# A change to a kernel

A Trainium2 kernel in Tile. Each change is traced through the code before it is run; then its result is given, and at the end why.

## The inputs

From the reference program:

~~~python
D_MODEL = 2048
BATCH = 1
SEQ = 256
DEPTH = 1
GDN_HEADS = D_MODEL // 256
GDN_HEAD_DIM = 128
GDN_WIDTH = GDN_HEADS * GDN_HEAD_DIM
CONV_WIDTH = 4
CHUNK = 64
DSA_HEADS = D_MODEL // 256
DSA_HEAD_DIM = 128
DSA_WIDTH = DSA_HEADS * DSA_HEAD_DIM
IDX_HEADS = D_MODEL // 256
IDX_HEAD_DIM = 64
TOPK_MAX = 256
Q_BLOCK = 128
REL_BUCKETS = 32
REL_MAX_DIST = 128
D_FF = -(-8 * D_MODEL // (3 * 256)) * 256
DEEPNORM_ALPHA = (2 * DEPTH) ** 0.25
DEEPNORM_BETA = (8 * DEPTH) ** -0.25
LN_EPS = 1e-5
RMS_EPS = 1e-6
SPLIT_SIZES = (
    3 * GDN_WIDTH,
    GDN_HEADS,
    GDN_HEADS,
    GDN_WIDTH,
    DSA_WIDTH, DSA_WIDTH, DSA_WIDTH,
    IDX_HEADS * IDX_HEAD_DIM,
    IDX_HEAD_DIM,
    IDX_HEADS,
    D_MODEL,
    D_MODEL,
)
D_IN = sum(SPLIT_SIZES)
kernel_name = 'hybrid_gdn_dsa_deepnorm_block'
_drawn_inputs = setup_inputs
def setup_inputs(seed: int = 0) -> dict:
    key = jax.random.key(seed)
    ks = jax.random.split(key, 16)
    f32 = jnp.float32
    def nrm(k, shape, scale):
        return jax.random.normal(k, shape, f32) * scale
    x = nrm(ks[0], (BATCH, SEQ, D_MODEL), 1.0)
    rel_bias = nrm(ks[1], (REL_BUCKETS, DSA_HEADS), 0.5)
    w_in = nrm(ks[2], (DEPTH, D_MODEL, D_IN), D_MODEL ** -0.5)
    conv_w = nrm(ks[3], (DEPTH, CONV_WIDTH, 3 * GDN_WIDTH), CONV_WIDTH ** -0.5)
    a_log = jnp.log(jax.random.uniform(ks[4], (DEPTH, GDN_HEADS), f32, 1.0, 16.0))
    dt = jnp.exp(jax.random.uniform(ks[5], (DEPTH, GDN_HEADS), f32, math.log(1e-3), math.log(1e-1)))
    dt_bias = dt + jnp.log(-jnp.expm1(-dt))
    gdn_norm_w = 1.0 + nrm(ks[6], (DEPTH, GDN_HEAD_DIM), 0.02)
    w_branch_a = nrm(ks[7], (DEPTH, GDN_WIDTH, D_MODEL), GDN_WIDTH ** -0.5)
    w_branch_b = nrm(ks[8], (DEPTH, DSA_WIDTH, D_MODEL), DSA_WIDTH ** -0.5)
    w_out = nrm(ks[9], (DEPTH, D_MODEL, D_MODEL), DEEPNORM_BETA * D_MODEL ** -0.5)
    ln1_g = 1.0 + nrm(ks[10], (DEPTH, D_MODEL), 0.02)
    ln1_b = nrm(ks[11], (DEPTH, D_MODEL), 0.02)
    w_ffn_in = nrm(ks[12], (DEPTH, D_MODEL, 2 * D_FF), D_MODEL ** -0.5)
    w_ffn_out = nrm(ks[13], (DEPTH, D_FF, D_MODEL), DEEPNORM_BETA * D_FF ** -0.5)
    ln2_g = 1.0 + nrm(ks[14], (DEPTH, D_MODEL), 0.02)
    ln2_b = nrm(ks[15], (DEPTH, D_MODEL), 0.02)
    return {'x': x, 'rel_bias': rel_bias, 'w_in': w_in, 'conv_w': conv_w, 'a_log': a_log,
            'dt_bias': dt_bias, 'gdn_norm_w': gdn_norm_w, 'w_branch_a': w_branch_a,
            'w_branch_b': w_branch_b, 'w_out': w_out, 'ln1_g': ln1_g, 'ln1_b': ln1_b,
            'w_ffn_in': w_ffn_in, 'w_ffn_out': w_ffn_out, 'ln2_g': ln2_g, 'ln2_b': ln2_b}
def setup_inputs(seed=0):
    import zlib
    import numpy as np
    out = dict(_drawn_inputs(seed))
    spreads = {}
    factors = {'gdn_norm_w': 23.3,
     'ln1_g': 2.751,
     'ln1_b': 2.789,
     'ln2_g': 21.509,
     'ln2_b': 21.274,
     'rel_bias': 6.121}
    for name, (base, spread) in spreads.items():
        noise = np.random.default_rng([zlib.crc32(name.encode()), seed]).standard_normal(out[name].shape)
        drawn = base * np.exp(spread * noise) if base else spread * noise
        out[name] = __import__('jax').numpy.asarray(drawn.astype(out[name].dtype))
    for name, factor in factors.items():
        out[name] = (out[name] * factor).astype(out[name].dtype)
    return out
~~~

## The kernel

This version passes the check below. Parts that the changes do not touch are left out, as marked.

~~~python
import math
from contextlib import ExitStack
import concourse.bass as bass
import concourse.tile as tile
from concourse import mybir
from concourse._compat import with_exitstack
F32 = mybir.dt.float32
F32R = mybir.dt.float32r
U32 = mybir.dt.uint32
AF = mybir.ActivationFunctionType
OP = mybir.AluOpType
AX = mybir.AxisListType
PSUM = bass.MemoryType.PSUM
DRAM = bass.MemoryType.DRAM
P = 128
S = 256
D = 2048
KT = D // P
H = 8
NTB = S // P
D_FF = 5632
FT = D_FF // P
ALPHA = 2.0 ** 0.25
LN_EPS = 1e-5
RMS_EPS = 1e-6
HD_SCALE = 128 ** -0.5
BIG = 1e30
TAKEN = -3e38
TOPK = 64
LEAD = 70
LN1_AHEAD = ((20, 20, 20), (38, 32, 22))
X1T_WAIT = ((5, 1, 1, 1), (6, 1, 2, 2))
# ... lines 33 to 42 stand in the diff
OUT_AT = (8, 9, 10)
LN2_LOAD = (5, 7, 9, 11)
FETCH = (6, 8, 11, 14, 15, 18)
HELD = 4
N_WARM = 9
C_ID, C_TRI, C_ONE, C_M1, C_M2, C_M3, C_LV, C_SH = 0, 128, 256, 384, 512, 640, 768, 960
C_N = 1088
@with_exitstack
def block_kernel(ctx: ExitStack, tc: tile.TileContext, xT, x, cpack, onehot, relb, convw, alog, dtb, gnw,
                 ws, wws, win, wz, wgt, wba, wbb, woa, wob, wfi, wfg, wfo, ln1g, ln1b, ln2g, ln2b, out):
    nc = tc.nc
    cst = ctx.enter_context(tc.tile_pool(name="cst", bufs=1, side="left"))
    wp = ctx.enter_context(tc.tile_pool(name="wp", bufs=4, side="left"))
    sm = ctx.enter_context(tc.tile_pool(name="sm", bufs=1, side="left"))
    acc = ctx.enter_context(tc.tile_pool(name="acc", bufs=4, space=PSUM))
    aux = ctx.enter_context(tc.tile_pool(name="aux", bufs=4, space=PSUM))
    dr = ctx.enter_context(tc.tile_pool(name="dr", bufs=1, space=DRAM))
    def ps_aux():
        return aux.tile([P, 512], F32, name="aux", tag="aux")
    def ps_acc():
# ... lines 63 to 65 left out
    def chunk(src, pool=None, lead=LEAD):
        n = src.shape[1]
        pool = pool or wp
        with tc.high_priority(offset=lead):
            raw = wp.tile([P, n], F32, name="raw", tag="raw")
            nc.sync.dma_start(raw, src)
            hi = pool.tile([P, n], F32R, name="hi", tag="hi")
            nc.scalar.copy(hi, raw)
            lo = pool.tile([P, n], F32R, name="lo", tag="lo")
            nc.vector.tensor_sub(lo, raw, hi.bitcast(F32))
        return hi, lo
# ... lines 77 to 79 left out
    def start(gen, at_once=False):
        chains.append([gen, clock[0] + (next(gen) if at_once else 0)])
# ... lines 82 to 96 left out
    def event(name):
        done[name] = clock[0]
# ... lines 99 to 101 left out
    def ws_mm(pss, hi, lo, k0, kn, rh, rl, ncol):
        per = hi.shape[1] // (ncol * P)
        hv = hi.rearrange("p (k c) -> p k c", k=per)
        lv = lo.rearrange("p (k c) -> p k c", k=per)
        for kk in range(per):
            k = k0 + kk
            for c in range(ncol):
                o = pss[c // 2][:, (c % 2) * S:(c % 2 + 1) * S]
# ... lines 110 to 116 left out
    def group_ws(srcs):
        pss = [ps_acc(), ps_acc()]
        for ci, src in enumerate(srcs):
            hi, lo = chunk(src)
            hv = hi.rearrange("p (k c) -> p k c", k=4)
            lv = lo.rearrange("p (k c) -> p k c", k=4)
            for kk in range(4):
# ... lines 124 to 128 left out
                for c in range(2):
                    nc.tensor.matmul(pss[c][:, :S], lv[:, kk, cs[c]], xh[:, k, :], start=False, stop=(k == KT - 1),
# ... lines 131 to 133 left out
    def join(dst, ps):
        t = p1.tile([P, S], F32, name="half2", tag="half2", bufs=2)
        nc.scalar.copy(t, ps[:, S:])
        nc.vector.tensor_add(dst, ps[:, :S], t)
    def xs_mm(ps, hi, lo, ci, n, lh, ll, tb):
        hv = hi.rearrange("p (k c) -> p k c", k=2)
        lv = lo.rearrange("p (k c) -> p k c", k=2)
# ... lines 141 to 147 left out
    def block_xs(srcs, lh, ll, ps=ps_acc):
        pss = [ps(), ps()]
        for ci, src in enumerate(srcs):
            hi, lo = chunk(src)
            for tb in range(NTB):
                xs_mm(pss[tb], hi, lo, ci, len(srcs), lh, ll, tb)
            tick()
        return pss
    def block_xs_stag(srcs, lh, ll, extra, after):
        pss = [ps_acc(), ps_acc()]
        n = len(srcs)
        held = []
        for ci, src in enumerate(srcs):
            hi, lo = chunk(src, extra if n - 8 <= ci < n - 4 else None)
            xs_mm(pss[0], hi, lo, ci, n, lh, ll, 0)
            if ci < n - 8:
                xs_mm(pss[1], hi, lo, ci, n, lh, ll, 1)
            else:
                held.append((ci, hi, lo))
            tick()
        after(0, pss[0])
        for ci, hi, lo in held:
            xs_mm(pss[1], hi, lo, ci, n, lh, ll, 1)
            tick()
        after(1, pss[1])
    def split(hi, lo, src):
        nc.scalar.copy(hi, src)
        nc.vector.tensor_sub(lo, src, hi.bitcast(F32))
    def bc(ap, shape):
        return ap.to_broadcast(shape)
    def mm3(o, sh, sl, hi, lo, first, last):
        nc.tensor.matmul(o, sh, hi, start=first, stop=False)
        nc.tensor.matmul(o, sh, lo, start=False, stop=False)
        nc.tensor.matmul(o, sl, hi, start=False, stop=last)
    def pair_chunks(src, q, pool=None):
        return [chunk(src[2 * q + j], pool) for j in range(2)]
    def plain(bank, cks, sh, sl, q, j, n, tb, last, first=False):
        k = 2 * q + (j + n) % 2
        ts = slice(tb * P, tb * P + P)
        hi, lo = cks[j]
        cs = slice(n * 512, (n + 1) * 512)
        mm3(bank[2 * tb + n], sh[:, k, ts], sl[:, k, ts], hi[:, cs], lo[:, cs], first and j == 0, last and j == 1)
    def plain_pair(bank, src, sh, sl, q, first, last):
        cks = pair_chunks(src, q)
        for j in range(2):
            for n in range(2):
# ... lines 194 to 223 stand in the diff
        mm3(bank[1], *form(3), *b22, False, False)
        mm3(bank[0], sh[:, kb, t0], sl[:, kb, t0], *b21, False, False)
        tick()
        mm3(wbank[3], *form(0), *t1, first, last)
        mm3(wbank[2], *form(2), *t3, first, last)
        mm3(wbank[1], *form(1), *t2, first, last)
        mm3(bank[2], sh[:, kb, t1s], sl[:, kb, t1s], *t4, False, False)
        tick()
    def forms(g, a1, a2, b1, b2):
        nc.vector.tensor_sub(g[0], a2, b2)
# ... lines 234 to 243 left out
    X2 = [xpool.tile([P, KT // 4, 2, S], F32R, name=f"X2_{i}") for i in range(4)]
    XH = [t[:, :, 0] for t in X2]
    XL = [t[:, :, 1] for t in X2]
    class KV:
        def __init__(self, tiles):
            self.t = tiles
# ... lines 250 to 253 left out
    rp = ctx.enter_context(tc.tile_pool(name="rp", bufs=1, side="left", reuse_waits="tile"))
    ph1 = ExitStack()
    p1 = ph1.enter_context(tc.tile_pool(name="p1", bufs=1, side="left"))
    def T(name, shape, dtype=F32, tag=None):
        return p1.tile(shape, dtype, name=name, tag=tag or name)
    s_kT, s_qT = (rp.tile([P, H, S], F32, name=n, tag=f"x1_{tb}") for tb, n in enumerate(("s_kT", "s_qT")))
    s_vT = T("s_vT", [P, H, S])
    s_rv = T("s_rv", [P, NTB, H, P])
    s_mn = T("s_mn", [P, NTB, H, P])
    s_u = T("s_u", [P, NTB * H, P])
    s_t = T("s_t", [P, NTB * H, P])
    s_in = T("s_in", [P, NTB, H, P])
    s_bm = T("s_bm", [P, H, S])
# ... lines 267 to 274 stand in the diff
    alog_t = T("alog", [P, H])
    dtb_t = T("dtb", [P, H])
    cw = T("cw", [P, 24, 4])
    gnw_t = T("gnw", [P, 1])
    oneh = s_e.rearrange("p a h d -> p (a h d)")
    def C(o, n=P, p=P):
        return cp[:p, o - P:o - P + n]
    def t16(name):
        return T(name, [P, NTB, H])
    bidx = [0]
# ... lines 285 to 293 left out
            start(chain(c, group_ws([wws[b, k] for k in range(4)]), ev if c else None, *args))
    def join_chain(c, pss, ev, dst, free=None):
        if free:
            yield free
        for i, ps in enumerate(pss):
            join(dst[:, c + i], ps)
        if ev:
            event(ev)
    def need(*names):
        for n in names:
# ... lines 304 to 311 stand in the diff
    nc.vector.memset(s_bm[:, 0], 0.0)
    a = ps_aux()
    for _ in range(N_WARM):
        nc.tensor.matmul(a[:, :P], s_bm[:, 0, :P], s_bm[:, 0, P:], start=True, stop=True)
    pk = ps_aux()
    pss = [ps_acc(), ps_acc()]
    srcs = w_in_block()
    for i in range(8):
        k0 = 2 * i
        parts = [srcs[i]] if i > 2 else [srcs[i][:, :512], srcs[i][:, 512:]]
        for j, src in enumerate(parts):
            k, n = k0 + j, 2 // len(parts)
# ... lines 324 to 326 left out
            hi, lo = chunk(src, lead=0)
            ws_mm(pss, hi, lo, k0 + j, KT, xh, xl, 4)
        if i % 2:
            ww = slice((i - 1) * 256, (i + 1) * 256)
            nc.sync.dma_start(wsr[:, ww], ws[i // 2])
            split(wsh[:, ww], wsl[:, ww], wsr[:, ww])
            ws_mm([pk], wsh[:, ww], wsl[:, ww], k0 - 2, KT, xh, xl, 1)
        if i == 5:
            nc.sync.dma_start(ident, cpack[:, C_ID:C_ID + P])
            nc.sync.dma_start(cp, cpack[:, P:])
            for dst, src in ((cw, convw), (alog_t, alog), (dtb_t, dtb), (oneh[:32, :384], onehot),
                             (oneh[:32, 384:392], relb), (gnw_t, gnw)):
                nc.sync.dma_start(dst, src)
    smT = T("smT", [P, S])
    nc.scalar.copy(smT, pk[:, :S])
    kiT = T("kiT", [P, S])
    smt = T("smt", [P, NTB, 24])
    tab = T("tab", [H, 384])
    d_tab = dr.tile([16, H, 384], F32, name="d_tab")
    gc, egc, beta = t16("gc"), t16("egc"), t16("beta")
    kd = T("kd", [P, H])
# ... lines 348 to 350 left out
    def rsqrt(dst, src, n):
        nc.gpsimd.tensor_tensor(dst, src, n, op=OP.pow)
    def taps(y, src, c):
        nc.scalar.activation(y, src, AF.Copy, scale=cw[:, c, 3:4])
        for j in (1, 2, 3):
            nc.vector.scalar_tensor_tensor(y[:, j:], src[:, :S - j], cw[:, c, 3 - j:4 - j], y[:, j:],
                                           op0=OP.mult, op1=OP.add)
    def conv_first(dst, pss):
        for i in range(4):
            taps(dst[:, i, :], pss[i // 2][:, (i % 2) * S:(i % 2 + 1) * S], 8 + i)
        nc.scalar.activation(dst[:, 0:4], dst[:, 0:4], AF.Silu)
    def conv_chain(c, pss, ev, dst, c0):
        pres = []
        for ps in pss:
            pre = p1.tile([P, S], F32, name="pre", tag="pre", bufs=2)
# ... lines 366 to 368 left out
        for i, pre in enumerate(pres):
            taps(dst[:, c + i, :], pre, c0 + c + i)
        yield 1
        nc.scalar.activation(dst[:, c:c + 2], dst[:, c:c + 2], AF.Silu)
        if ev:
            event(ev)
    def v4(a):
        return a.rearrange("p (h j) -> p h j", h=4)
    def quad(fn, ps=ps_aux):
# ... lines 378 to 381 left out
    def gates_chain():
        yield 1
        a = ps_aux()
        nc.tensor.matmul(a[:, :S], C(C_SH, P, 64), smT[0:64, :], start=True, stop=True)
        nc.vector.tensor_copy(kiT, a[:, :S])
        a = ps_aux()
        for tb in range(NTB):
            nc.tensor.transpose(a[:, tb * 24:(tb + 1) * 24], smT[64:88, tb * P:(tb + 1) * P], ident[64:88, 64:88])
        nc.vector.tensor_copy(smt.rearrange("p a b -> p (a b)"), a[:, :48])
        a = ps_aux()
        nc.tensor.matmul(a[:H, :384], oneh[:32, 384:392], oneh[:32, :384], start=True, stop=True)
        nc.scalar.copy(tab, a[:H, :384])
        nc.gpsimd.dma_start(d_tab.rearrange("r h x -> h r x"), bc(tab[:, None, :], [H, 16, 384]))
        u = t16("u")
        nc.vector.tensor_add(u, smt[:, :, 8:16], bc(dtb_t[:, None, :], [P, NTB, H]))
# ... lines 397 to 402 left out
        ea = T("ea", [P, H])
        nc.scalar.activation(ea, alog_t, AF.Exp)
        w1 = t16("w1")
        nc.vector.tensor_scalar(w1, eu, 1.0, None, op0=OP.add)
        dl = t16("dl")
        nc.vector.scalar_tensor_tensor(dl, w1, -1.0, eu, op0=OP.add, op1=OP.subtract)
# ... lines 409 to 415 left out
        nc.vector.scalar_tensor_tensor(sp, u, 0.0, lw, op0=OP.max, op1=OP.add)
        g = t16("g")
        nc.vector.scalar_tensor_tensor(g, sp, -1.0, bc(ea[:, None, :], [P, NTB, H]), op0=OP.mult, op1=OP.mult)
        nc.vector.tensor_scalar(eb, eb, 1.0, None, op0=OP.add)
        nc.vector.reciprocal(beta, eb)
        yield 5
        a = ps_aux()
# ... lines 423 to 425 left out
        a = ps_aux()
# ... lines 427 to 430 left out
        for tb in range(NTB):
            s_t4 = s_e[:, tb]
            for hh in range(2):
                hs = slice(hh * 4, hh * 4 + 4)
                a = quad(lambda o, i: nc.tensor.transpose(o, bc(gc[:, tb, hh * 4 + i:hh * 4 + i + 1], [P, P]), ident))
                nc.vector.tensor_tensor(s_t4[:, hs, :], v4(a), bc(gc[:, tb, hs, None], [P, 4, P]), op=OP.subtract)
            nc.vector.tensor_tensor(s_mn[:, tb], bc(C(C_M1)[:, None, :], [P, H, P]), s_t4, op=OP.subtract)
            nc.vector.tensor_tensor(s_in[:, tb], bc(C(C_M2)[:, None, :], [P, H, P]), s_t4, op=OP.add)
            nc.scalar.activation(s_mn[:, tb], s_mn[:, tb], AF.Exp)
            nc.scalar.activation(s_in[:, tb], s_in[:, tb], AF.Exp)
            yield 1
        nc.gpsimd.memset(s_u, 0.0)
        event("decay")
    def sumsq_q(h0):
# ... lines 445 to 447 left out
        for tb in range(NTB):
            a = quad(lambda o, i: nc.tensor.transpose(o, sq[:, i, tb * P:(tb + 1) * P], ident))
            nc.vector.tensor_reduce(ssq[:, tb, h0:h0 + 4, None], v4(a), axis=AX.X, op=OP.add)
# ... lines 451 to 454 left out
    def merge(b):
        n = P // (2 * b)
        hi = (64, P) if n == 1 else (0, P)
        w = 64 if n == 1 else 96
        uv = s_u.rearrange("p t (n two b) -> p t n two b", two=2, b=b)
        if n == 1:
            mp, up = mnv[:, :, 0:64], s_u[:, :, 0:64]
        else:
            mp = s_sq.rearrange("p (t c) -> p t c", c=64)
            up = s_e.rearrange("p a h d -> p (a h d)")[:, 0:1024].rearrange("p (t c) -> p t c", c=64)
            nc.scalar.copy(up.rearrange("p t (n b) -> p t n b", n=n), uv[:, :, :, 0, :])
        for q in range(2):
            a = ps_aux()
            for i in range(8):
                t = q * 8 + i
                nc.tensor.matmul(a[0:64, i * 64:(i + 1) * 64], mp[hi[0]:hi[1], t, :], uv[hi[0]:hi[1], t, :, 1, :],
                                 start=True, stop=True)
            dst = s_ak[0:64, q * 512:(q + 1) * 512]
            if q % 2:
                nc.vector.tensor_copy(dst, a[0:64])
            else:
                nc.scalar.copy(dst, a[0:64])
                yield 1
        for q in range(4):
            a = ps_aux()
            for i in range(4):
                nc.tensor.transpose(a[0:64, i * w:(i + 1) * w], up[0:w, q * 4 + i, :], ident[0:w, 0:w])
            dst = s_t[0:64, q * 4:q * 4 + 4, 0:w]
            src = a[0:64, 0:4 * w].rearrange("p (t d) -> p t d", t=4)
            if q % 2:
                nc.vector.tensor_copy(dst, src)
# ... lines 486 to 490 left out
        for q in range(2):
# ... lines 492 to 496 left out
            dst = uv[0:w, q * 8:q * 8 + 8, :, 1, :]
# ... lines 498 to 503 left out
    def key_chain():
# ... lines 505 to 508 left out
        for tb in range(NTB):
            for hh in range(2):
# ... lines 511 to 514 left out
                hs = slice(hh * 4, hh * 4 + 4)
# ... lines 516 to 519 left out
                nc.vector.tensor_scalar(ssk[:, tb, hs], ssk[:, tb, hs], RMS_EPS, None, op0=OP.add)
                nc.vector.reciprocal(rk2[:, tb, hs], ssk[:, tb, hs])
                nc.vector.scalar_tensor_tensor(nb[:, tb, hs], rk2[:, tb, hs], -1.0, beta[:, tb, hs],
# ... lines 523 to 529 left out
        nc.scalar.copy(s_sq.rearrange("p (t n b) -> p t n b", n=2, b=32),
                       mnv.rearrange("p t (n two b) -> p t n two b", two=2, b=32)[:, :, :, 0, :])
        nc.vector.tensor_mul(nbe, nb, egc)
        nc.gpsimd.tensor_mul(rkb, rk, beta)
        sef = s_e.rearrange("p a h d -> p (a h d)")
# ... lines 535 to 545 left out
        for i in range(1, 32):
            m, j = (i + 1) // 2, i + i % 2
            nc.vector.tensor_tensor(td[:, :m, :j], xd[:, :m, :j], bc(md[:, i:i + 1, :j], [P, m, j]), op=OP.mult)
            nc.vector.tensor_reduce(xd[:, :m, i:i + 1], td[:, :m, :j], axis=AX.X, op=OP.add)
# ... lines 550 to 552 left out
        for h in range(2):
            nc.scalar.dma_start(d_x.rearrange("b t (m two) j -> two (b t) m j", two=2)[h], xd[h * 64:h * 64 + 64])
        yield 2
        for b in range(4):
            nc.scalar.dma_start(s_u[b * 32:(b + 1) * 32, :, b * 32:(b + 1) * 32], d_x[b].rearrange("t c j -> c t j"))
        yield INV_WAIT
        yield "qc1s"
        yield from merge(32)
        yield from merge(64)
        event("inv")
    def query_chain():
        yield "qc0"
        yield 3
        yield from sumsq_q(0)
        yield "qc1"
        yield 3
        yield from sumsq_q(4)
        event("qc1s")
        nc.vector.tensor_scalar(ssq, ssq, RMS_EPS, None, op0=OP.add)
# ... lines 572 to 575 left out
        for tb in range(NTB):
            for hh in range(2):
# ... lines 578 to 580 left out
                iv = s_in[:, tb, hh * 4:hh * 4 + 4]
                nc.vector.tensor_mul(iv, v4(a), iv)
                yield 1
        event("intra")
    vn = s_e
# ... lines 586 to 594 left out
    def value_chain():
        for h0, ev in ((0, "vc0"), (4, "vc1")):
            yield ev
            yield VT_WAIT
            for tb in range(NTB):
                a = quad(lambda o, i: nc.tensor.transpose(o, s_vT[:, h0 + i, tb * P:(tb + 1) * P], ident))
                nc.vector.tensor_mul(s_rv[:, tb, h0:h0 + 4], v4(a), bc(rkb[:, tb, h0:h0 + 4, None], [P, 4, P]))
        event("vt")
# ... lines 603 to 605 left out
        for a, hs in heads4(lambda o, h: nc.tensor.transpose(o, s_kT[:, h, 0:P], ident)):
            nc.vector.tensor_mul(kdec[:, hs], a, bc(kd[:, hs, None], [P, 4, P]))
        for a, hs in heads4(lambda o, h: mm1(o, s_u[:, h, :], s_rv[:, 0, h, :])):
            nc.scalar.copy(vn[:, 0, hs], a)
        yield 2
        for a, hs in heads4(lambda o, h: mm1(o, kdec[:, h, :], vn[:, 0, h, :])):
            nc.scalar.copy(st[:, hs], a)
        yield 1
        for a, hs in heads4(lambda o, h: mm1(o, s_in[:, 0, h, :], vn[:, 0, h, :])):
            nc.scalar.copy(so[:, 0, hs], a)
        yield 1
        for a, hs in heads4(lambda o, h: mm1(o, s_kT[:, h, P:], st[:, h, :])):
            for i in range(4):
                h = hs.start + i
                nc.vector.scalar_tensor_tensor(s_rv[:, 1, h], a[:, i], nbe[:, 1, h:h + 1], s_rv[:, 1, h],
                                               op0=OP.mult, op1=OP.add)
        yield 1
        for a, hs in heads4(lambda o, h: mm1(o, s_qT[:, h, P:], st[:, h, :])):
            nc.vector.tensor_mul(so[:, 1, hs], a, bc(egc[:, 1, hs, None], [P, 4, P]))
        yield 1
        for a, hs in heads4(lambda o, h: mm1(o, s_u[:, H + h, :], s_rv[:, 1, h, :])):
            nc.scalar.copy(vn[:, 1, hs], a)
        event("v1")
        yield 2
        for a, hs in heads4(lambda o, h: mm1(o, s_in[:, 1, h, :], vn[:, 1, h, :])):
            nc.vector.tensor_add(so[:, 1, hs], a, so[:, 1, hs])
        for tb in range(NTB):
            sqo = vn[:, tb]
            nc.scalar.activation(sqo, so[:, tb], AF.Square)
            nc.vector.tensor_reduce(fo[:, tb, :, None], sqo, axis=AX.X, op=OP.add)
        nc.vector.scalar_tensor_tensor(fo, fo, 1.0 / P, rq2, op0=OP.mult, op1=OP.mult)
        nc.vector.tensor_scalar(fo, fo, RMS_EPS, None, op0=OP.add)
        rsqrt(fo, fo, half)
        nc.gpsimd.tensor_mul(fo, fo, rq)
        event("o")
    qiT = s_bm[:, 0:4]
    am = {}
    def index_chain():
        yield "qi"
        yield 1
        for tb in range(NTB):
            ns = P * (tb + 1)
            nh = 512 // ns
            sc = T(f"sc{tb}", [P, ns])
            for g0 in range(0, H, 2 * nh):
                pair = [ps_aux(), ps_aux()]
# ... lines 652 to 656 left out
                for odd in range(2):
                    rel = p1.tile([P, 512], F32, name="rel", tag="rel", bufs=2)
                    nc.scalar.activation(rel, pair[odd], AF.Relu)
                    for i in range(nh):
# ... lines 661 to 665 left out
                        else:
                            nc.vector.scalar_tensor_tensor(sc, r, wcol, sc, op0=OP.mult, op1=OP.add)
                yield 2
            nc.vector.tensor_add(sc[:, ns - P:], sc[:, ns - P:], C(C_M3))
            wk = T(f"wk{tb}", [P, ns])
            m8 = T(f"m8{tb}", [P, 8])
# ... lines 672 to 676 left out
            nc.vector.tensor_scalar(wk, wk, 0.5 * TAKEN, -BIG, op0=OP.is_gt, op1=OP.mult)
            nc.vector.tensor_add(wk[:, ns - P:], wk[:, ns - P:], C(C_M3))
            am[tb] = wk
        for b in range(8):
            nc.gpsimd.dma_start(s_bm[b * 16:(b + 1) * 16],
                                bass.AP(tensor=d_tab.tensor, offset=d_tab.offset + 127 - 16 * b,
                                        ap=[[H * 384 - 1, 16], [384, H], [1, S]]))
        event("mask")
    qbT = s_vT
    vb = s_u.rearrange("p (a h) d -> p a (h d)", a=NTB)
# ... lines 687 to 692 stand in the diff
        yield "o"
        yield 1
        for tb in range(NTB):
            ns = P * (tb + 1)
            nh = 512 // ns
            L = lg[tb]
            nc.gpsimd.tensor_tensor(L, s_bm[:, :, S - ns:], bc(am[tb][:, None, :], [P, H, ns]), op=OP.add)
            for g0 in range(0, H, nh):
                a = ps_aux()
                for i in range(nh):
# ... lines 703 to 705 left out
                nc.vector.scalar_tensor_tensor(lv, a.rearrange("p (h t) -> p h t", h=nh), HD_SCALE, lv,
                                               op0=OP.mult, op1=OP.add)
                if g0 + nh == 4:
                    yield 1
            mx = T(f"mx{tb}", [P, H])
            nc.vector.tensor_reduce(mx[:, :, None], L, axis=AX.X, op=OP.max, negate=True)
            sume = T(f"sume{tb}", [P, H])
# ... lines 713 to 718 left out
        event("lg")
        yield 4
        for a, hs in heads4(lambda o, h: nc.tensor.transpose(o, lg[0][:, h, :], ident)):
            nc.scalar.copy(pt0[:, hs], a)
        yield 1
        for q in range(4):
            a = quad(lambda o, i: nc.tensor.transpose(o, lg[1][:, q * 2 + i // 2, (i % 2) * P:(i % 2 + 1) * P], ident))
            dst = pt1[:, q * 4:q * 4 + 4].rearrange("p h d -> p (h d)")
            if q % 2:
                nc.vector.tensor_copy(dst, a)
            else:
                nc.scalar.copy(dst, a)
# ... lines 731 to 737 stand in the diff
                    h = hh * 4 + i
                    for kb in range(tb + 1):
                        nc.tensor.matmul(o, vb[:, kb, h * P:(h + 1) * P], pt0[:, h] if tb == 0 else pt1[:, h * 2 + kb],
                                         start=(kb == 0), stop=(kb == tb))
                a = quad(pv)
                hs = slice(hh * 4, hh * 4 + 4)
                split(oh_[:, hs, tb * P:(tb + 1) * P], ol_[:, hs, tb * P:(tb + 1) * P], v4(a))
            yield 1
        event("ob")
    zt = s_rv.rearrange("p a h d -> p a (h d)")
    def out_gate_chain():
        yield "z"
        nc.scalar.activation(s_rv, s_rv, AF.Silu)
        for tb in range(NTB):
            for h in range(H):
                nc.vector.scalar_tensor_tensor(so[:, tb, h], so[:, tb, h], fo[:, tb, h:h + 1], s_rv[:, tb, h],
                                               op0=OP.mult, op1=OP.mult)
# ... lines 755 to 764 stand in the diff
        event("oa")
    for ch in (gates_chain, key_chain, query_chain, value_chain, index_chain, attend_chain, out_gate_chain):
        start(ch())
    conv_first(s_kT, pss)
    event("kc0")
    for dst, h0, c0, ev in ((s_kT, 4, 12, "kc1"), (s_qT, 0, 0, "qc0"), (s_qT, 4, 4, "qc1"),
                            (s_vT, 0, 16, "vc0"), (s_vT, 4, 20, "vc1")):
        groups(conv_chain, ev, dst[:, h0:h0 + 4], c0)
    groups(join_chain, "qi", qiT)
    def token_block(dst, j, *free):
        pss = block_xs(w_in_block(), xh, xl)
        need(*free)
        for tb, ps in enumerate(pss):
            nc.scalar.copy(dst[:, tb, j * 512:(j + 1) * 512], ps)
    groups(join_chain, None, qbT[:, :4], "vt")
    groups(join_chain, None, qbT[:, 4:])
# ... lines 781 to 806 stand in the diff
        ks = slice(2 * q % 4, 2 * q % 4 + 2)
        nc.vector.tensor_add(x32, XH[q // 2][:, ks].bitcast(F32), XL[q // 2][:, ks].bitcast(F32))
        forms([g[:, j] for j in range(4)], x32[:, 0, :P], x32[:, 0, P:], x32[:, 1, :P], x32[:, 1, P:])
        split(*dst, g)
    def sums_chain(v, wbank):
        p1_, n6, n7, n5 = wbank
        nc.scalar.copy(v[0], p1_)
        nc.scalar.copy(v[2], n6)
        nc.vector.tensor_sub(v[2], v[2], p1_)
        nc.vector.tensor_add(v[1], n5, v[2])
# ... lines 817 to 825 stand in the diff
                at[q]()
            if q in sevens:
# ... lines 828 to 853 stand in the diff
        a = quad(lambda o, i: nc.tensor.transpose(o, src[tb][:, (j * 4 + i) * P:(j * 4 + i + 1) * P], ident))
        split(XH[j][:, :, tb * P:(tb + 1) * P], XL[j][:, :, tb * P:(tb + 1) * P], v4(a))
    def merged_chain(j):
        yield 1 if j < 3 else 2
        for tb in range(NTB):
            with tc.high_priority(offset=LEAD):
                transposed_split(ga, j, tb)
            yield 1
        if 2 * j in OQ:
# ... lines 863 to 895 stand in the diff
                nc.vector.tensor_add(gv, gv, gb[tb][:, js])
        start(merged_chain(j))
    x1 = [None, None]
    stats = {}
    def out_block(tb, g, n):
        j = 2 * g + n
        return x1[tb][:, j * 512:(j + 1) * 512]
    def seven_chain(g, wbank, m):
        p1_, n6, n7, n5 = wbank
        v11, v12, v21, v22 = (out_block(tb, g, n) for tb in range(NTB) for n in range(2))
        def scaled(v, other, op=OP.add):
            nc.vector.scalar_tensor_tensor(v, v, ALPHA, other, op0=OP.mult, op1=op)
        nc.scalar.copy(m, n6)
# ... lines 909 to 917 left out
        scaled(v21, m, OP.subtract)
# ... lines 919 to 925 left out
    def load_x():
        for tb in range(NTB):
            x1[tb] = rp.tile([P, D], F32, name=f"x1_{tb}", tag=f"x1_{tb}")
            nc.gpsimd.dma_start(x1[tb], x[:, tb, :])
    bank = x_group(woa, OQ, ps_acc, ps_aux, gates_form, home,
                   lambda wbank: seven_chain(0, wbank, mnv.rearrange("p t d -> p (t d)")[:, 1024:1536]), {2: load_x})
    finish()
    for tb in range(NTB):
        for n in range(2):
            add_out(tb, 0, n, bank[2 * tb + n])
    ph1.close()
    d_x1 = dr.tile([NTB, P, D], F32, name="d_x1")
# ... lines 938 to 940 left out
    def h_tile(pool, i):
        hH[i], hL[i] = (pool.tile([P, 4, S], F32R, name=f"{hl}{i}", tag=f"{hl}{i}") for hl in ("hH", "hL"))
    d_h = dr.tile([FT // 4, 2, P, 1024], F32, name="d_h")
    def passing():
        return [hp_.tile([P, 4, S], F32R, name="pass", tag=f"{hl}0") for hl in ("hH", "hL")]
    def put_out(i, hl):
        for j, t in enumerate(hl):
# ... lines 948 to 959 left out
    def ln_load(pool, gsrc, bsrc):
        gt = pool.tile([P, D], F32, name="lng")
        bt = pool.tile([P, D], F32, name="lnb")
        nc.gpsimd.dma_start(gt, bass.AP(tensor=gsrc.tensor, offset=gsrc.offset, ap=[[0, P], [1, D]]))
        nc.gpsimd.dma_start(bt, bass.AP(tensor=bsrc.tensor, offset=bsrc.offset, ap=[[0, P], [1, D]]))
        return gt, bt
    def add_res(tb, j, ps):
        v = x1[tb][:, j * 512:(j + 1) * 512]
        nc.vector.scalar_tensor_tensor(v, v, ALPHA, ps, op0=OP.mult, op1=OP.add)
        nc.vector.bn_stats(stats[tb][:, j, :], v)
    def ln(tb, gt, bt, after, ahead=(0, 0, 0)):
        def first(j):
            v = x1[tb][:, j * 512:(j + 1) * 512]
            nc.vector.scalar_tensor_tensor(v, v, mv[:, 0:1], gt[:, j * 512:(j + 1) * 512],
                                           op0=OP.subtract, op1=OP.mult)
        def second(j):
            v = x1[tb][:, j * 512:(j + 1) * 512]
            nc.vector.scalar_tensor_tensor(v, v, rs, bt[:, j * 512:(j + 1) * 512], op0=OP.mult, op1=OP.add)
            after(j, v)
        with tc.high_priority(offset=ahead[0]):
# ... lines 980 to 982 left out
            nc.vector.tensor_scalar(ve, mv[:, 1:2], LN_EPS, None, op0=OP.add)
            rs = sm.tile([P, 1], F32, name="rs", tag="rs", bufs=2)
            rsqrt(rs, ve, hv)
            first(0)
        with tc.high_priority(offset=ahead[1]):
            second(0)
        with tc.high_priority(offset=ahead[2]):
            for j in (1, 2, 3):
                first(j)
                second(j)
    g1, b1 = ln_load(gp, ln1g, ln1b)
    for tb, ps in enumerate(block_xs([wob[0, i] for i in range(8)], xh, xl, ps_aux)):
        add_res(tb, 2, ps)
    def x1T_chain(tb):
        for j in range(4):
            yield X1T_WAIT[tb][j]
            with tc.high_priority(offset=3 * LEAD):
                transposed_split(x1, j, tb)
        if tb:
            event("x1")
    def wo_last(tb, ps):
        ahead = LN1_AHEAD[tb]
        with tc.high_priority(offset=ahead[0]):
# ... lines 1006 to 1010 left out
    for tag, shape, dtype, n in (("v", [P, 512], F32, 4), ("fg", [P, 2, 4, P], F32, 1),
                                 ("gs", [P, 2, 2, 4, P], F32R, 1)):
        fp.tile(shape, dtype, name=tag, tag=tag, bufs=n)
    def fv():
        return fp.tile([P, 512], F32, name="v", tag="v", bufs=4)
    def gated(tb, ps):
        pv = ps.rearrange("p (f two c) -> p f two c", two=2, c=P)
# ... lines 1018 to 1031 left out
    block_xs_stag([wfi[0, k] for k in range(8)], xh, xl, ex,
                  lambda tb, ps: start(h_chain(0, tb, gated(tb, ps), ps_aux)))
# ... lines 1034 to 1038 left out
    for tag, dtype, i in (("wraw", F32, 7), ("wt", F32, 8), ("thi", F32R, 9), ("tlo", F32R, 10)):
        f_home[tag] = [0, [hp2.tile([P, 1024], dtype, name=f"f_{tag}", tag=f"{hl}{i}") for hl in ("hH", "hL")]]
# ... lines 1041 to 1045 left out
    def f_forms_chain():
        yield "x1"
        for tb in range(NTB):
            yield 2
            nc.sync.dma_start(d_x1[tb], x1[tb])
        t = [rp.tile([P, 2, 2, 4, P], F32R, name="f_form", tag=f"x1_{tb}") for tb in range(NTB)]
        for i, q in enumerate((4, 2, 6)):
            yield 1
            f_form[q] = t[i // 2][:, i % 2, 0], t[i // 2][:, i % 2, 1]
            x_form(q, f_form[q], fv(), fv())
    start(f_forms_chain())
    for tb, ps in enumerate(block_xs([wfi[1, k] for k in range(8)], xh, xl)):
        start(h_chain(1, tb, gated(tb, ps), ps_acc))
    d_g = dr.tile([len(WALL), P, 1024], F32, name="d_g")
    def hidden_chain(i, bank, v, std):
        for tb in range(NTB):
            g, u = v[2 * tb:2 * tb + 2]
            nc.vector.tensor_tensor(g, bank[2 * tb], g, op=OP.subtract if tb else OP.add)
            nc.scalar.activation(g, g, AF.Silu)
            nc.vector.tensor_add(u, bank[2 * tb + 1], u)
        for tb in range(NTB):
# ... lines 1067 to 1072 left out
        with tc.high_priority(offset=LEAD // 2):
            for tb in range(NTB):
                nc.scalar.copy(hq[tb], a[tb])
        at = OUT_AT[i - 1] if i < 3 else i - 3
# ... lines 1077 to 1079 left out
        for tb in range(NTB):
# ... lines 1081 to 1084 left out
        ps = [p for p in (2 * at, 2 * at + 1) if p in WALL]
# ... lines 1086 to 1098 left out
    for i in range(1, NG + 1):
        std, shared = (ps_aux, ps_acc) if i % 2 else (ps_acc, ps_aux)
        sums = []
        def places():
            sums.extend(fv() for _ in range(4))
            return sums
        bank = x_group(wfg[i - 1], FQ[i - 1], std, shared, f_form, fhome, lambda wbank: sums_chain(places(), wbank))
        if i == NG:
            h_tile(hp2, 7)
        start(hidden_chain(i, bank, sums, std), at_once=True)
# ... lines 1109 to 1111 left out
        return wq.tile([P, 1024], F32 if tag in ("wt", "wraw") else F32R, name=tag, tag=tag,
                       bufs=2 if tag in ("wt", "wraw") else 3)
# ... lines 1114 to 1119 left out
    def group(g, ps_std, ps_w, n):
        nonlocal wq, mp_
        bank = [ps_std() for _ in range(4)]
        for q in range(n):
# ... lines 1124 to 1134 left out
            if q == WQ[g][0]:
                wbank = [ps_w() for _ in range(4)]
# ... lines 1137 to 1153 left out
        src = (ln2g, ln2b)[i // 2]
        ln2_t.append(hp_.tile([P, 1024], F32, name=f"ln2_{i}", tag=("hH0", "hL0", "hH1", "hL1")[i]))
        nc.gpsimd.dma_start(ln2_t[i], bass.AP(tensor=src.tensor, offset=src.offset + i % 2 * 1024, ap=[[0, P], [1, 1024]]))
    bank = group(0, ps_aux, ps_acc, FT // 2)
    assert not chains
    for tb in range(NTB):
        for n in range(2):
            add_out(tb, 0, n, bank[2 * tb + n])
    bank = group(1, ps_acc, ps_aux, FT // 2 - HELD)
    wqs.close()
    ex2 = fh.enter_context(tc.tile_pool(name="ex2", bufs=4, side="left", reuse_waits="tile"))
    held = []
# ... lines 1166 to 1193 left out
def _consts():
# ... lines 1195 to 1214 left out
    oh = (np.arange(32)[:, None] == bucket[None, :]).astype(np.float32)
    return c, oh
def _arrays(i):
# ... lines 1218 to 1243 left out
    c, oh = _consts()
# ... lines 1245 to 1260 left out
        "wba": tiled(np.asarray(i["w_branch_a"])[0], 2),
        "wbb": tiled(np.asarray(i["w_branch_b"])[0], 2),
# ... lines 1263 to 1287 left out
~~~

## The check

Each version is built for the chip and then run in the instruction-level simulator with its race detector on. The run must end, and the outputs must be finite and agree with the reference within bounds. A version can fail by a data race, a semaphore race, a deadlock, NaN or inf, wrong values, a read of memory that it has not written, or a refusal by the build. The simulator fills memory that was never written with NaN and refuses most reads of bytes that still belong to an earlier tile. Tile gives a tile its slot at its first write; tiles of one tag take their slots in the order in which the code first writes them, while other ready work may be reordered; a deadlock over slots is found when the kernel is built. The race detector takes semaphore waits and drains, with what follows from them, as order. Queue order serves between TensorE's matmuls and transposes, except in the row-tile case below; on another engine it does not order a compute instruction's write after an earlier compute instruction's read, whatever the distance. It also counts as data races, when nothing orders them, two engines on one PSUM bank and 32-partition quadrant, reads included; two matmuls from different row tiles of one tiling mode into one bank and quadrant; and two Pool instructions in which different Q7 cores both read or both write the same 16 partitions, the cores being counted from each operand's start partition. A wait on an engine's compute instruction covers its earlier compute instructions. Most reads of SBUF or PSUM bytes last written under another tensor's name are refused, padding included.

## Change 1, to the kernel above

~~~diff
--- before.py
+++ after.py
@@ -33,10 +33,10 @@
 INV_WAIT = 6
 VT_WAIT = 6
 WQ = ((3, 5, 7, 9, 10, 12, 13, 16, 17, 19), (3, 5, 7, 8, 10, 12, 13, 16))
-GQ = ((2, 4, 6),) * 2 + ((0, 2, 4, 6),) * 2
-GO = (range(8),) * 2 + ((1, 3, 2, 4, 5, 0, 6, 7), (1, 0, 3, 2, 5, 4, 6, 7))
+GQ = ((2, 4, 6), (2, 4, 6), (0, 2, 4, 6), (2, 4, 6))
+GO = (range(8), range(8), (1, 3, 2, 4, 5, 6, 0, 7), range(8))
 ZQ = (2, 4, 6)
-ZO = (0, 1, 3, 5, 2, 4, 6, 7)
+ZO = (0, 1, 3, 2, 4, 5, 6, 7)
 OQ = (2, 4, 6)
 WALL = sorted({*WQ[0], *WQ[1]})
 FQ = ((4, 6), *[(2, 4, 6)] * 9)
@@ -194,30 +194,55 @@
                 for tb in range(NTB):
                     plain(bank, cks, sh, sl, q, j, n, tb, last, first)
             tick()
-    def seven_pair(bank, wbank, src, sh, sl, q, form, home, first, last):
-        with tc.high_priority(offset=LEAD):
-            ra = home("wraw")
-            nc.sync.dma_start(ra, src[2 * q])
-            rb = wp.tile([P, 1024], F32, name="raw", tag="raw")
-            nc.sync.dma_start(rb, src[2 * q + 1])
+    def hl_parts(v, hi, lo):
+        nc.scalar.copy(hi, v)
+        nc.vector.tensor_sub(lo, v, hi.bitcast(F32))
+        return [(hi[:, i:i + 512], lo[:, i:i + 512]) for i in range(0, v.shape[1], 512)]
+    def sum13(t, ra, rb):
+        nc.vector.tensor_tensor(t.rearrange("p (a n) -> p a n", a=2), ra.rearrange("p (a n) -> p a n", a=2),
+                                bc(rb[:, None, 512:], [P, 2, 512]), op=OP.add)
+    def sum24(t, t13, ra, rb):
+        nc.vector.tensor_add(t[:, :512], t13[:, :512], ra[:, 512:])
+        nc.vector.tensor_add(t[:, 512:], t[:, :512], rb[:, :512])
+    def early_sums(src, q, home, ready):
+        ra, rb = home("wraw"), home("wraw")
+        nc.sync.dma_start(ra, src[2 * q])
+        nc.sync.dma_start(rb, src[2 * q + 1])
+        yield 2
+        t13, t24 = home("wt"), home("wt")
+        sum13(t13, ra, rb)
+        yield 1
+        sum24(t24, t13, ra, rb)
+        yield 1
+        t1, t3 = hl_parts(t13, home("thi"), home("tlo"))
+        yield 1
+        t2, t4 = hl_parts(t24, home("thi"), home("tlo"))
+        ready[q] = t1, t2, t3, t4
+    def seven_pair(bank, wbank, src, sh, sl, q, form, home, first, last, ready={}):
+        if q in ready:
+            t1, t2, t3, t4 = ready.pop(q)
+            (hi, lo), (hi1, lo1) = chunk(src[2 * q]), chunk(src[2 * q + 1][:, :512])
+            b11, b22 = ((hi[:, i:i + 512], lo[:, i:i + 512]) for i in (0, 512))
+            b21 = hi1, lo1
             form = form(q)
-            def parts(v, hi, lo):
-                nc.scalar.copy(hi, v)
-                nc.vector.tensor_sub(lo, v, hi.bitcast(F32))
-                return [(hi[:, i:i + 512], lo[:, i:i + 512]) for i in range(0, v.shape[1], 512)]
-            def chunk_parts(v):
-                n = v.shape[1]
-                return parts(v, *(wp.tile([P, n], F32R, name=t, tag=t) for t in ("hi", "lo")))
-            b11, b22 = chunk_parts(ra)
-            b21, = chunk_parts(rb[:, :512])
-            t13 = home("wt")
-            nc.vector.tensor_tensor(t13.rearrange("p (a n) -> p a n", a=2), ra.rearrange("p (a n) -> p a n", a=2),
-                                    bc(rb[:, None, 512:], [P, 2, 512]), op=OP.add)
-            t24 = home("wt")
-            nc.vector.tensor_add(t24[:, :512], t13[:, :512], ra[:, 512:])
-            nc.vector.tensor_add(t24[:, 512:], t24[:, :512], rb[:, :512])
-            t1, t3 = parts(t13, home("thi"), home("tlo"))
-            t2, t4 = parts(t24, home("thi"), home("tlo"))
+        else:
+            with tc.high_priority(offset=LEAD):
+                ra = home("wraw")
+                nc.sync.dma_start(ra, src[2 * q])
+                rb = wp.tile([P, 1024], F32, name="raw", tag="raw")
+                nc.sync.dma_start(rb, src[2 * q + 1])
+                form = form(q)
+                def chunk_parts(v):
+                    n = v.shape[1]
+                    return hl_parts(v, *(wp.tile([P, n], F32R, name=t, tag=t) for t in ("hi", "lo")))
+                b11, b22 = chunk_parts(ra)
+                b21, = chunk_parts(rb[:, :512])
+                t13 = home("wt")
+                sum13(t13, ra, rb)
+                t24 = home("wt")
+                sum24(t24, t13, ra, rb)
+                t1, t3 = hl_parts(t13, home("thi"), home("tlo"))
+                t2, t4 = hl_parts(t24, home("thi"), home("tlo"))
         ka, kb = 2 * q, 2 * q + 1
         t0, t1s = slice(0, P), slice(P, S)
         mm3(wbank[0], sh[:, ka, t0], sl[:, ka, t0], *b11, first, last)
@@ -267,8 +292,7 @@
     s_e = T("s_e", [P, 2, H, P])
     s_ak = T("s_ak", [P, 1024])
     s_sq = T("s_sq", [P, 1024])
-    oh_ = T("oh_", [P, H, S], F32R)
-    ol_ = T("ol_", [P, H, S], F32R)
+    first_ = [T(n, [P, H * S], F32R, tag=t) for n, t in (("wsh", "oh_"), ("wsl", "ol_"))]
     mnv = s_mn.rearrange("p a h d -> p (a h) d")
     kbv = s_t.rearrange("p (h t) d -> p h (t d)", h=H)
     cp = T("cp", [P, C_N - P])
@@ -304,8 +328,7 @@
             assert n in done, n
     xraw = [s_vT, s_rv.rearrange("p a h d -> p (a h) d").rearrange("p (k two) d -> p k (two d)", two=2)]
     wsr = s_mn.rearrange("p a h d -> p (a h d)")
-    wsh = oh_.rearrange("p h t -> p (h t)")
-    wsl = ol_.rearrange("p h t -> p (h t)")
+    wsh, wsl = first_
     warm = sm.tile([P, 1], F32, name="warm")
     nc.vector.memset(warm, 0.0)
     nc.scalar.copy(warm, warm)
@@ -687,6 +710,7 @@
     pt0 = s_e[:, 1]
     pt1 = s_in.rearrange("p a h d -> p (a h) d")
     lg = {0: s_e[:, 0], 1: s_bm}
+    out_hl = []
     def attend_chain():
         yield "kb"
         yield "mask"
@@ -731,7 +755,9 @@
             if q == 1:
                 yield 1
         yield "vb"
-        yield 2
+        yield "zready"
+        out_hl.extend(T(n, [P, H, S], F32R) for n in ("oh_", "ol_"))
+        oh_, ol_ = out_hl
         for tb in range(NTB):
             for hh in range(2):
                 def pv(o, i):
@@ -755,10 +781,10 @@
                 if h % 4 == 3:
                     yield 2
         yield "bb"
-        yield 2
+        yield 1
         for tb in range(NTB):
             for a, hs in heads4(lambda o, h: nc.tensor.transpose(o, so[:, tb, h, :], ident)):
-                oh, ol = (t[:, hs, tb * P:(tb + 1) * P] for t in (oh_, ol_))
+                oh, ol = (t[:, hs, tb * P:(tb + 1) * P] for t in out_hl)
                 nc.scalar.activation(oh, a, AF.Copy, scale=gnw_t[:, 0:1])
                 nc.vector.scalar_tensor_tensor(ol, a, gnw_t[:, 0:1], oh.bitcast(F32), op0=OP.mult, op1=OP.subtract)
             yield 1
@@ -781,26 +807,52 @@
     groups(join_chain, None, kbv[:, :4], "inv")
     groups(join_chain, "kb", kbv[:, 4:], "inv")
     gates_home, gates_form = {}, {}
-    def rows_buffers():
-        for tag, dtype, old in (("wraw", F32, "s_vT"), ("wt", F32, "s_t")):
-            gates_home[tag] = [0, T("z_" + tag, [P, 2, 1024], dtype, tag=old)]
-        for i, tag in enumerate(("thi", "tlo")):
-            gates_home[tag] = [0, rp.tile([P, 2, 1024], F32R, name="z_" + tag, tag=f"x1_{i}")]
+    def halves(*tiles):
+        return [0, [t[:, i] for t in tiles for i in range(2)]]
+    def two(name, dtype, old):
+        return T(name, [P, 2, 1024], dtype, tag=old)
+    def z_chain():
+        yield "v1"
+        yield 1
+        t0 = [rp.tile([P, 2, 1024], F32R, name=f"z_t{i}", tag=f"x1_{i}") for i in range(2)]
+        wt = two("z_wt", F32, "ol_")
+        gates_home.update(wraw=halves(two("z_wraw", F32, "oh_")), wt=halves(wt), thi=halves(t0[0]), tlo=halves(t0[1]))
         for q, old in ((4, "s_ak"), (6, "s_sq")):
             t = T(f"g_form{q}", [P, 2, 4, P], F32R, tag=old)
             gates_form[q] = t[:, 0], t[:, 1]
         gates_form[2] = [p1.tile([P, 4, P], F32R, name="g_form2", tag="rel", bufs=2) for _ in range(2)]
+        yield from early_sums(wz, ZQ[0], home, z_ready)
+        yield 1
+        x_form(ZQ[0], gates_form[ZQ[0]], wt[:, 0, :512], wt[:, 0, 512:])
+        yield "lg"
+        t1 = two("z_t2", F32R, "s_vT"), two("z_t3", F32R, "s_t")
+        for tag, *t in zip(("thi", "tlo"), t0, t1):
+            gates_home[tag] = halves(*t)
+            gates_home[tag][0] = 2
+        yield from early_sums(wz, ZQ[1], home, z_ready)
+        for q in ZQ[1:]:
+            yield 1
+            x_form(q, gates_form[q], wt[:, 0, :512], wt[:, 0, 512:])
+        event("zready")
     def gates_buffers():
-        for tag, dtype, old in (("wraw", F32, "s_e"), ("wt", F32, "s_bm"), ("thi", F32R, "s_in"), ("tlo", F32R, "s_u")):
-            gates_home[tag] = [0, T("g_" + tag, [P, 2, 1024], dtype, tag=old)]
+        for tag, old in (("wraw", "s_e"), ("wt", "s_bm")):
+            gates_home[tag] = halves(two("g_" + tag, F32, old))
+        for i, (tag, old) in enumerate((("thi", "s_in"), ("tlo", "s_u"))):
+            t = rp.tile([P, 2, 1024], F32R, name="g2_" + tag, tag=f"x1_{i}")
+            gates_home[tag] = halves(two("g_" + tag, F32R, old), t)
     def home(tag):
         e = gates_home[tag]
         e[0] += 1
-        return e[1][:, e[0] % 2]
-    def forms_chain(qs, room):
+        return e[1][(e[0] - 1) % len(e[1])]
+    def late_form(q):
+        t = T(f"g_form{q}", [P, 2, 4, P], F32R, tag="s_rv")
+        gates_form[q] = t[:, 0], t[:, 1]
+        room = gates_home["wt"][1][0]
+        x_form(q, gates_form[q], room[:, :512], room[:, 512:])
+    def ga_chain(src, qs):
         for q in qs:
-            yield 1
-            x_form(q, gates_form[q], room[:, :512], room[:, 512:])
+            yield from early_sums(src, q, home, ga_ready)
+        event("gaready")
     def x_form(q, dst, x32, g):
         x32 = x32.rearrange("p (k t) -> p k t", k=2)
         g = g.rearrange("p (i t) -> p i t", i=4)
@@ -817,9 +869,8 @@
         yield 1
         nc.vector.tensor_add(v[2], v[2], n7)
         nc.vector.tensor_add(v[3], n5, v[2])
-    def x_group(src, sevens, std, shared, form_of, home, sums, at={}, order=range(KT // 2)):
+    def x_group(src, sevens, std, shared, form_of, home, sums, at={}, order=range(KT // 2), ready={}):
         bank = [std() for _ in range(4)]
-        bank[1], bank[2] = bank[2], bank[1]
         sevens = [q for q in order if q in sevens]
         for q in order:
             if q in at:
@@ -828,26 +879,32 @@
                 if q == sevens[0]:
                     wbank = [shared() for _ in range(4)]
                 seven_pair(bank, wbank, src, xh, xl, q, lambda q: lambda f: [t[:, f] for t in form_of[q]], home,
-                           q == sevens[0], q == sevens[-1])
+                           q == sevens[0], q == sevens[-1], ready)
                 if q == sevens[-1]:
                     start(sums(wbank))
             else:
                 plain_pair(bank, src, xh, xl, q, q == order[0], q == order[-1])
         return bank
+    def z_group():
+        v = [zt[:, tb, n * 512:(n + 1) * 512] for tb in range(NTB) for n in range(2)]
+        bank = x_group(wz, ZQ, ps_acc, ps_aux, gates_form, home, lambda wbank: sums_chain(v, wbank),
+                       {ZQ[0]: lambda: need("ob", "zready")}, ZO, z_ready)
+        for j in range(4):
+            nc.vector.tensor_tensor(v[j], bank[j], v[j], op=OP.subtract if j == 2 else OP.add)
     def gate_group(dst, i):
         c0 = i % 2 * 1024
-        v = [dst[tb][:, c0 + n * 512:c0 + n * 512 + 512] for tb in range(NTB) for n in range(2)]
+        v = []
+        def places():
+            d = dst()
+            v.extend(d[tb][:, c0 + n * 512:c0 + n * 512 + 512] for tb in range(NTB) for n in range(2))
+            return v
         std, shared = (ps_aux, ps_acc) if i in (0, 3) else (ps_acc, ps_aux)
-        bank = x_group(wgt[i], GQ[i], std, shared, gates_form, home, lambda wbank: sums_chain(v, wbank), order=GO[i])
+        at = {GO[i][2]: lambda: need("oa", "gaready")} if i == 2 else {}
+        bank = x_group(wgt[i], GQ[i], std, shared, gates_form, home, lambda wbank: sums_chain(places(), wbank), at,
+                       GO[i], ga_ready if i == 2 else {})
         for j in range(4):
             nc.vector.tensor_tensor(v[j], bank[j], v[j], op=OP.subtract if j == 2 else OP.add)
             nc.scalar.activation(v[j], v[j], AF.Sigmoid)
-    def z_group():
-        v = [zt[:, tb, n * 512:(n + 1) * 512] for tb in range(NTB) for n in range(2)]
-        bank = x_group(wz, ZQ, ps_acc, ps_aux, gates_form, home, lambda wbank: sums_chain(v, wbank),
-                       {ZQ[0]: lambda: need("ob")}, ZO)
-        for j in range(4):
-            nc.vector.tensor_tensor(v[j], bank[j], v[j], op=OP.subtract if j == 2 else OP.add)
     def rows(t):
         return t.rearrange("p h t -> p (h t)")
     def transposed_split(src, j, tb):
@@ -863,33 +920,45 @@
             yield 1
             room = s_mn.rearrange("p a h d -> p (a h d)")
             x_form(2 * j, gates_form[2 * j], room[:, :512], room[:, 512:1024])
+    g_rows = {}
+    def gb_rows():
+        if "b" not in g_rows:
+            g_rows["b"] = [T(f"gb{tb}", [P, D], tag=t) for tb, t in enumerate(("s_vT", "s_t"))]
+        return g_rows["b"]
+    def ga_rows():
+        if "a" not in g_rows:
+            for tag in ("thi", "tlo"):
+                gates_home[tag] = [0, gates_home[tag][1][:2]]
+            g_rows["a"] = [rp.tile([P, D], F32, name=f"ga{tb}", tag=f"x1_{tb}") for tb in range(NTB)]
+        return g_rows["a"]
+    z_ready, ga_ready = {}, {}
+    start(z_chain())
     token_block(vb, 0, "v1")
     token_block(vb, 1)
     event("vb")
     need("lg", "o", "mask")
-    rows_buffers()
-    start(forms_chain(ZQ, gates_home["wt"][1][:, 0]))
     z_group()
     event("z")
-    gb = [T(f"gb{tb}", [P, D], tag=t) for tb, t in enumerate(("s_vT", "s_t"))]
     gates_buffers()
     for i in range(2):
-        gate_group(gb, i)
-    ga = [rp.tile([P, D], F32, name=f"ga{tb}", tag=f"x1_{tb}") for tb in range(NTB)]
-    late = T("g_form0", [P, 2, 4, P], F32R, tag="s_rv")
-    gates_form[0] = late[:, 0], late[:, 1]
-    start(forms_chain((0,), gates_home["wt"][1][:, 0]))
+        gate_group(gb_rows, i)
+    gb = gb_rows()
+    for tag in ("thi", "tlo"):
+        gates_home[tag][0] = 0
+    late_form(0)
+    start(ga_chain(wgt[2], (2, 4)))
     for j in range(4):
         js = slice(j * 512, (j + 1) * 512)
-        for tb, ps in enumerate(block_xs([wbb[j, k] for k in range(4)], oh_, ol_, ps_acc if j == 2 else ps_aux)):
+        for tb, ps in enumerate(block_xs([wbb[j, k] for k in range(4)], *out_hl, ps_acc if j == 2 else ps_aux)):
             nc.vector.tensor_mul(gb[tb][:, js], ps, gb[tb][:, js])
     event("bb")
     for i in range(2):
-        gate_group(ga, 2 + i)
+        gate_group(ga_rows, 2 + i)
+    ga = ga_rows()
     need("oa")
     for j in range(4):
         js = slice(j * 512, (j + 1) * 512)
-        for tb, ps in enumerate(block_xs([wba[j, k] for k in range(4)], oh_, ol_, ps_aux if j == 3 else ps_acc)):
+        for tb, ps in enumerate(block_xs([wba[j, k] for k in range(4)], *out_hl, ps_aux if j == 3 else ps_acc)):
             gv = ga[tb][:, js]
             with tc.high_priority(offset=LEAD if j == 3 else 0):
                 nc.vector.tensor_mul(gv, ps, gv)
~~~

### Trace

1. The diff, in order.
 - Constants: `GQ[3]` loses q=0. `GO[2]` becomes (1,3,2,4,5,6,0,7), `GO[3]` becomes range(8), and `ZO` becomes (0,1,3,2,4,5,6,7).
 - `seven_pair` gains a `ready` dict. `early_sums` forms T13 and T24 ahead of time in `home` buffers. For a ready q, only B11, B22 and B21 are loaded, by `chunk`.
 - `first_`: the startup `wsh`, `wsl` become separate tiles under tags `oh_`, `ol_`.
 - `attend_chain` waits on `"zready"` and only then makes new `oh_`, `ol_` tiles (tags `oh_`, `ol_`), kept in `out_hl`.
 - The chain before `event("oa")` waits 1 instead of 2 and reads `out_hl`.
 - `z_chain` takes `z_wraw` on tag `oh_`, `z_wt` on tag `ol_`, `z_t0/1` on `x1_0/1`, later `z_t2/3` on `s_vT`, `s_t`. `gates_buffers` and `home` are rewritten, and `late_form` and `ga_chain` are new.
 - `x_group` drops the swap of `bank[1]`, `bank[2]` and passes `ready`. `z_group` asserts `need("ob", "zready")`. `gate_group` takes its destination lazily.
 - The main line starts `z_chain` before `token_block(vb, 0, "v1")`.

2. Does the arithmetic of a ready pair match the direct one? `sum13` gives t13 = ra + rb[:,512:] on both halves, and `sum24` gives ra[:,512:] + t13[:,:512], then that plus rb[:,:512]. The removed lines did the same operations with the same operands. `b11, b22` are the halves of `chunk(src[2q])`, and `b21` is the first half of the second row block, as before. The values agree.

3. Could dropping the swap of `bank[1]` and `bank[2]` change results? `plain` indexes `bank[2 * tb + n]`, and `seven_pair` and the combining loop index the same list. The swap moved only which tile each index names. Closed.

4. Who writes `wsh`, `wsl` before they are read? `split(wsh[:, ww], wsl[:, ww], wsr[:, ww])` writes each 512-column slice and `ws_mm([pk], ...)` reads that slice. Each tile is [128, 2048] F32R, 8 KiB per partition, equal to the old `oh_`. The next tile on the tag, `z_wraw` [128,2,1024], is also 8 KiB. The startup users finish long before. Closed.

5. Are the four-slot rings in `z_chain` right? For `wraw` there are two halves with a counter. The first `early_sums` (q=2) takes halves 0 and 1, and the second (q=4) takes 0 and 1 again. For `thi`, q=2 uses `z_t0` halves 0 and 1. The list then becomes [t0, t0, t2, t2] with the counter at 2, so q=4 takes indices 2 and 3. The matmuls of q=2 keep their operands. `zip(("thi","tlo"), t0, t1)` pairs thi with `z_t0`, `z_t2` and tlo with `z_t1`, `z_t3`. Correct up to q=4.

6. ZQ is (2,4,6), but `early_sums` runs only for `ZQ[0]` and `ZQ[1]`. What does q=6 do? `if q in ready` fails, so the else branch runs: `ra = home("wraw")`, then `t13 = home("wt")` and `t24 = home("wt")`. Between `z_chain` and `gates_buffers()`, which follows `z_group()`, nothing rebinds `gates_home["wraw"]` or `["wt"]`; the loop after `"lg"` rebinds only `thi` and `tlo`. So q=6 writes and reads `z_wraw` half 0 and both halves of `z_wt`.

7. Has the slot of `z_wraw` been handed on by then? `p1` has bufs=1 and `T` uses the tag, so `oh_` and `z_wraw` share one slot, and `ol_` and `z_wt` another. `attend_chain` writes the new tiles after `"zready"`: `split(oh_[:, hs, ...], ol_[:, hs, ...], v4(a))`, followed by `event("ob")`. `z_group` has `{ZQ[0]: lambda: need("ob", "zready")}`, so all of these splits are written in the code before q=2, hence before q=6. The accesses of `z_wraw` by q=6 therefore come after the first write of its successor in the same slot. A tile's release depends on all its accessors, so `oh_` cannot have its slot before the reads by q=6 are done.

8. Might the scheduler run the part of q=6 that uses `z_wraw` ahead of the splits? Its load and sums sit under `high_priority(offset=LEAD)`, and none of them touches PSUM, so this needs checking. The last readers of ra include `chunk_parts(ra)`, which writes a new `hi` and `lo` from `wp`, bufs=4. Counting `hi` tiles in ZO order from q=2: q=2 takes two, q=4 two, q=5 (plain) two, and the b11 of q=6 is the seventh. With four slots, the seventh needs the first three back, including both of q=2.

9. When are q=2's `hi` tiles released? After their matmuls, the first being `mm3(wbank[0], ..., *b11, first, last)`. For z, `std` is `ps_acc` and `shared` is `ps_aux`, so `wbank` is four `aux` tiles out of bufs=4. All four `aux` slots must first be given up by the tiles written before them. The four immediately before in that tag include those of `quad(pv)`, two tb by two hh, written before `"ob"`. Each is read by its `split` and freed only after it.

10. The circle, followed round:
 - the split into `oh_` waits for the release of `z_wraw`;
 - that release waits for `chunk_parts(ra)` of q=6;
 - that waits for a `hi` slot held by q=2;
 - that waits for the matmuls into `wbank`;
 - `wbank` waits for `aux` slots held by the pv tiles;
 - those wait for the splits into `oh_`.
 `z_wt` and `ol_` form the same circle, because the `sum13` and `sum24` of q=6 write `z_wt` and need ra and rb. No priority opens it, since tiles of one tag are first written in code order.

11. Is there a second reading of this access? If the old tile were released when its successor takes the slot, q=6 would use a tile whose bytes belong to `oh_`. That would be a refusal or a clobber, still no pass. The printed release rule, on all accessors, gives the circle.

12. Remaining places, briefly. `ga_rows` is called at the last seven of group 2 (q=0). It cuts `thi`, `tlo` to two halves, so group 3 never touches `g2_thi`, `g2_tlo` after `ga0`, `ga1` take `x1_0`, `x1_1`. That hazard is closed there, in contrast to z. `late_form` puts `g_form0` on `s_rv` after `z` has been gated. `GQ[3]` without q=0 is consistent with range(8). `gb_rows` takes `s_vT` and `s_t` from `z_t2`, `z_t3` after z is finished.

13. Forecast. The sums and rings hold for q=2 and q=4. The third z pair still reaches into `z_wraw` and `z_wt`, whose only slots the output tiles must take earlier, and the wait closes on itself through `hi` and the `aux` banks on every schedule. The build should find a slot deadlock first. A refusal over use of a replaced tile is the lesser possibility.

Verdict before the run: it deadlocks (chance of passing: 4 in 100).

### Result

The version deadlocked.

~~~text
DeadlockException: Deadlock detected!
Tile oh__3732 (needed by I-3739, InstTensorCopy from kernel.py::174) is waiting for a slot of tag 'oh_' (without tag= or offset=, a tile's tag is its name) of pool 'p1' (bufs=1); all of that tag's slots are held by z_wraw_3300.
Tile aux_3806 (needed by I-3822, InstMatmult from kernel.py::179) is waiting for a slot of tag 'aux' (without tag= or offset=, a tile's tag is its name) of pool 'aux' (bufs=4); all of that tag's slots are held by aux_3734, aux_3741, aux_3772, aux_3783.
Tile hi_3878 (needed by I-3879, InstTensorCopy from kernel.py::73) is waiting for a slot of tag 'hi' (without tag= or offset=, a tile's tag is its name) of pool 'wp' (bufs=4); all of that tag's slots are held by hi_3812, hi_3818, hi_3845, hi_3851.
Tile raw_3957 (needed by I-3958, InstDMACopy from kernel.py::71) is waiting for a slot of tag 'raw' (without tag= or offset=, a tile's tag is its name) of pool 'wp' (bufs=4); all of that tag's slots are held by raw_3876, raw_3882, raw_3913, raw_3951.
If the tiles on a line above must be live at the same time, raise bufs= for their tag or give some of them another tag.
  line 1353, in kernel: with _tile.TileContext(nc) as tc:
~~~

## Trying a fix

Step 10 closes this circle, on steps 6 to 9: `oh__3732` waits for `z_wraw_3300`; `aux_3806`, `hi_3878` and `raw_3957` wait behind it. The q=6 pair needs scratch outside tags `oh_` and `ol_`; the `gates_buffers` tiles provide it once "ob" is written.

~~~diff
--- before.py
+++ after.py
@@ -889,5 +889,5 @@
         v = [zt[:, tb, n * 512:(n + 1) * 512] for tb in range(NTB) for n in range(2)]
         bank = x_group(wz, ZQ, ps_acc, ps_aux, gates_form, home, lambda wbank: sums_chain(v, wbank),
-                       {ZQ[0]: lambda: need("ob", "zready")}, ZO, z_ready)
+                       {ZQ[0]: lambda: need("ob", "zready"), ZQ[2]: gates_buffers}, ZO, z_ready)
         for j in range(4):
             nc.vector.tensor_tensor(v[j], bank[j], v[j], op=OP.subtract if j == 2 else OP.add)
@@ -940,5 +940,4 @@
     z_group()
     event("z")
-    gates_buffers()
     for i in range(2):
         gate_group(gb_rows, i)
~~~

The last accesses of `z_wraw` and `z_wt` now precede "zready", so the splits can take both slots. At q=6 the readers of `s_e`, `s_bm`, `s_in` and `s_u` are already written, and the tile total stays equal. The four-half rings only start one pair earlier, and `thi`, `tlo` are reset before `ga_chain`. What remains is a left-out reader of those tags, or a second fault in the later gate groups; both look less likely than a pass. Chance of passing: 77 in 100.

The patched version passed the check.

The run confirms that the lent slots were the fault and that no second deadlock lay behind; the patched version was not run on a chip. The patch cures the fault. It keeps the two prepared pairs of z and gives up none of the change, though q=6 still forms its sums unprepared. The earlier move of `thi` and `tlo` was not tested alone and is not proven necessary.

## Why change 1 failed

The deciding rule is Tile's release rule: a slot frees only after all accessors of its tile, and one tag's tiles are first written in code order. Before the change one `oh_` tile lasted throughout, and `z_wraw` stood on `s_vT`, which `gb` took only after `z_group()`. The splits into `oh_` thus had no lent tile to wait for.

On a chip. The build stops while the instructions are being ordered, so no program exists and nothing reaches a chip.

The trace in hindsight. The forecast was right, and steps 6 to 10 decided it. Counters recount: `wraw` and `wt` stand at 4, so q=6 takes `z_wraw` half 0 and both `z_wt` halves. Step 8's seventh `hi` is right; by count the ring already stopped at the fifth, q=5's first. Step 10 is false in "because the `sum13` and `sum24` of q=6 write `z_wt` and need ra and rb": neither load waits for `hi`, and `raw_3913`, likely q=6's rb, has its slot. What holds `z_wt` is `hl_parts(t13, ...)`: `thi` counter 4 of four gives `z_t0` half 0, still q=2's operand. The message does not name `ol_`. Step 11's alternative is settled: the build stopped on a deadlock. The patched version passed, which bears out that q=6 was the late user.

To carry over. When a tile is lent a single-slot tag that another tile takes next, list every later call that can still reach the lent tile, the unprepared trips included, and check that each is written before the next tile's first write, or can finish without waiting on that write, directly or through other slots.
